# A change to a kernel

A Trainium2 kernel in Tile for eight cores. Each change is traced through the code before it is run; then its result is given, and at the end why.

## The inputs

From the reference program:

~~~python
D_MODEL = 1024
BATCH = 1
SEQ = 256
DEPTH = 1
DEC_BATCH = 1
DEC_SEQ = 2048
PAST_LEN = 256
GRID_W = 64
N_HEADS_A = 8
HEAD_DIM = 64
W_A = N_HEADS_A * HEAD_DIM
W_B = 512
CONV_K = 31
CONV_PAD = CONV_K // 2
WIN_R_MAX = 8
WIN_C = 16
EPS = 1e-6
PROJ_SPLITS = (W_A, 2 * W_A, 3 * W_A, 4 * W_A, 4 * W_A + 2 * W_B, 4 * W_A + 3 * W_B)
D_IN = 4 * W_A + 3 * W_B + 2 * D_MODEL
kernel_name = "gated_natten_conformer_prefix_diffusion"
_drawn_inputs = setup_float32
def setup_float32(seed: int = 0) -> dict:
    key = jax.random.key(0)
    ks = jax.random.split(key, 20)
    n = jax.random.normal
    f32 = jnp.float32
    return {
        "x_prompt": n(ks[0], (BATCH, SEQ, D_MODEL), f32),
        "x_sample": n(ks[1], (DEC_BATCH, DEC_SEQ, D_MODEL), f32),
        "cache_k": n(ks[2], (DEC_BATCH, DEPTH, PAST_LEN, N_HEADS_A, HEAD_DIM), f32),
        "cache_v": n(ks[3], (DEC_BATCH, DEPTH, PAST_LEN, N_HEADS_A, HEAD_DIM), f32),
        "c": n(ks[4], (DEC_BATCH, D_MODEL), f32),
        "c_ctx": n(ks[5], (D_MODEL,), f32),
        "rms_g": 1.0 + 0.1 * n(ks[6], (DEPTH, D_MODEL), f32),
        "w_ada": 0.5 * D_MODEL ** -0.5 * n(ks[7], (DEPTH, D_MODEL, 3 * D_MODEL), f32),
        "b_ada": 0.01 * n(ks[8], (DEPTH, 3 * D_MODEL), f32),
        "w_in": D_MODEL ** -0.5 * n(ks[9], (DEPTH, D_MODEL, D_IN), f32),
        "b_in": 0.01 * n(ks[10], (DEPTH, D_IN), f32),
        "rel_bias": 0.1 * n(ks[11], (DEPTH, N_HEADS_A, 2 * WIN_R_MAX - 1, 2 * WIN_C - 1), f32),
        "dw_w": CONV_K ** -0.5 * n(ks[12], (DEPTH, CONV_K, W_B), f32),
        "dw_b": 0.01 * n(ks[13], (DEPTH, W_B), f32),
        "ln_g": 1.0 + 0.1 * n(ks[14], (DEPTH, W_B), f32),
        "ln_b": 0.01 * n(ks[15], (DEPTH, W_B), f32),
        "w_proj_a": W_A ** -0.5 * n(ks[16], (DEPTH, W_A, D_MODEL), f32),
        "w_proj_b": W_B ** -0.5 * n(ks[17], (DEPTH, W_B, D_MODEL), f32),
        "w_out": D_MODEL ** -0.5 * n(ks[18], (DEPTH, D_MODEL, D_MODEL), f32),
        "final_g": 1.0 + 0.1 * n(ks[19], (D_MODEL,), f32),
    }
def setup_float32(seed=0):
    import zlib
    import numpy as np
    out = dict(_drawn_inputs(seed))
    spreads = {}
    factors = {'cache_k': 8.0,
     'cache_v': 7.398,
     'b_ada': 4.474,
     'b_in': 6.309,
     'rel_bias': 64.0,
     'dw_b': 8.0,
     'ln_g': 7.644,
     'ln_b': 64.0}
    for name, (base, spread) in spreads.items():
        noise = np.random.default_rng([zlib.crc32(name.encode()), seed]).standard_normal(out[name].shape)
        drawn = base * np.exp(spread * noise) if base else spread * noise
        out[name] = __import__('jax').numpy.asarray(drawn.astype(out[name].dtype))
    for name, factor in factors.items():
        out[name] = (out[name] * factor).astype(out[name].dtype)
    return out
def setup_inputs():
    return {k: jnp.asarray(v).astype(jnp.bfloat16) for k, v in setup_float32(0).items()}
~~~

## The kernel

This version passes the check below. Parts that the changes do not touch are left out, as marked.

~~~python
import concourse.bass as bass
import concourse.tile as tile
from concourse import mybir
from concourse.expressions_rust import smax, smin
from concourse.replica_groups import get_cc_xor_peer_info
BF = mybir.dt.bfloat16
F32 = mybir.dt.float32
I32 = mybir.dt.int32
AF = mybir.ActivationFunctionType
OP = mybir.AluOpType
AX = mybir.AxisListType
ALL = ("core_a", "core_b", "hbm")
GROUPS = [list(range(8))]
NEG = -1.0e30
EPS = 1e-6
KW = (0, 8, 24, 32)
def input_shard_spec():
    return {
        "w_ada": (None, None, ALL),
        "b_ada": (None, ALL),
        "rel_bias": (None, ALL, None, None),
        "cache_k": (None, None, None, ALL, None),
        "cache_v": (None, None, None, ALL, None),
    }
def kernel(tc, ins, outs):
    from contextlib import ExitStack
    with ExitStack() as ctx:
        _body(ctx, tc, ins, outs)
def _body(ctx, tc, ins, outs):
    nc = tc.nc
    V, S, P, T = nc.vector, nc.scalar, nc.gpsimd, nc.tensor
    ET = mybir.EngineType
    one = ctx.enter_context(tc.sbuf_pool(name="one", bufs=1))
    wp = ctx.enter_context(tc.sbuf_pool(name="wp", bufs=7))
    wk = ctx.enter_context(tc.sbuf_pool(name="wk", bufs=2))
    ps = ctx.enter_context(tc.psum_pool(name="ps", bufs=2))
    SYNC = mybir.DependencyInfo(mybir.DependencyClass.Sync, mybir.DependencyReason.DATA)
    def after(inst, dep):
        tc.add_manual_dep(inst.ins, dep.ins.name, SYNC, reason="bus order")
    def st(shape, dt, name, tag=None):
        return one.tile(shape, dt, name=name, tag=tag or name)
    def mm_ps(name="mmps"):
        return ps.tile([128, 512], F32, name=name, tag="mm", bufs=2)
    def s_ps(shape, dt, name="sps"):
        return ps.tile(shape, dt, name=name, tag="s", bufs=2)
    def pt_ps(shape, dt, name="ptps"):
        return ps.tile(shape, dt, name=name, tag="pt", bufs=1)
    def o_ps(shape, dt, name="ops"):
        return ps.tile(shape, dt, name=name, tag="o", bufs=1)
# ... lines 50 to 54 left out
    def wchunk(c0, name, dep=None):
        t = wp.tile([128, 8, 512], BF, name=name, tag="w")
        d = nc.sync.dma_start(out=t[:], in_=w_in_v[:, :, c0:c0 + 512])
        if dep is not None:
            after(d, dep)
        return t
    man = tc.manual_schedule()
    man.__enter__()
    modall = st([128, 8, 6], F32, "modall")
    modcc = tc.collective(replica_groups=GROUPS, shared_outs=[modall[:]], sems=1)
    cc = modcc.__enter__()
    rows = st([96, 128], BF, "rows")
    nc.sync.dma_start(out=rows[0:8, :], in_=ins["c"][0].rearrange("(k p) -> k p", p=128))
    nc.sync.dma_start(out=rows[8:16, :], in_=ins["c_ctx"][:].rearrange("(k p) -> k p", p=128))
    wada = st([128, 8, 384], BF, "wada", "tc")
    nc.sync.dma_start(out=wada[:], in_=ins["w_ada"][0].rearrange("(k p) n -> p k n", p=128))
    ident = st([128, 128], BF, "ident")
    V.memset(ident[:], 0.0)
# ... lines 73 to 81 left out
    S.dma_start(out=rows[16:19, :], in_=ins["b_ada"][0].rearrange("(k p) -> k p", p=128))
    S.dma_start(out=rows[19:27, :], in_=ins["rms_g"][0].rearrange("(k p) -> k p", p=128))
    wz = wk.tile([128, 1536], BF, name="wz", tag="sb", bufs=2)
    V.memset(wz[:, 0:640], 0.0)
    VC = st([128, 2, 65], BF, "VC")
# ... lines 87 to 91 left out
    for i in range(2):
        nc.sync.dma_start(out=xs[:, i, :], in_=xs_in[bass.ds(pid * 256 + 128 * i, 128), :])
    w_v = wp.tile([128, 8, 512], BF, name="w_v", tag="w")
    nc.sync.dma_start(out=w_v[:, 0:4, :], in_=w_in_v[:, 0:4, 1024:1536])
    xh = st([128, 1024], BF, "xh", "tx")
    V.memset(xh[32:64, :], 0.0)
# ... lines 98 to 102 left out
    tpad = nc.dram_tensor("tpad", [872], BF)
    nc.sync.dma_start(out=tpad[264:729].unsqueeze(0), in_=ins["rel_bias"][0, 0].rearrange("a b -> (a b)").unsqueeze(0))
    nc.sync.dma_start(out=tpad[0:264].unsqueeze(0), in_=zrow[:, 0:264])
    nc.sync.dma_start(out=tpad[729:872].unsqueeze(0), in_=zrow[:, 0:143])
    L = st([128, 640], BF, "L")
    nh = st([128, 3], F32, "nh")
# ... lines 109 to 123 left out
    S.dma_start(out=rows[27:35, :].rearrange("k (a p) -> k a p", a=2),
                in_=b_in[0:1024].rearrange("(a k p) -> k a p", a=2, p=64))
    S.dma_start(out=rows[35:71, :], in_=b_in[1024:5632].rearrange("(k p) -> k p", p=128))
    S.dma_start(out=rows[71:75, :], in_=ins["dw_b"][0].rearrange("(k p) -> k p", p=128))
    S.dma_start(out=rows[75:79, :], in_=ins["ln_g"][0].rearrange("(k p) -> k p", p=128))
    S.dma_start(out=rows[79:83, :], in_=ins["ln_b"][0].rearrange("(k p) -> k p", p=128))
    hc = st([128, 16], F32, "hc")
    V.tensor_scalar(hc[:], pv[:, 0:16], 0.5, None, OP.mult)
    sc = st([128, 2, 8], BF, "sc")
    V.scalar_tensor_tensor(sc[:].rearrange("p a b -> p (a b)"), th[:], 1.0, hc[:], OP.add, OP.mult)
    vecA = st([128, 27], F32, "vecA")
    pvb = s_ps([128, 128], BF, "pvb")
    T.transpose(pvb[:, 0:27], rows[0:27, :], ident[0:27, 0:27])
    V.tensor_copy(vecA[:], pvb[:, 0:27])
    def heat(n):
        ph = mm_ps("ph")
        for _ in range(n):
            T.matmul(ph[:], lhsT=wz[:, 0:128], rhs=wz[:, 128:640], start=True, stop=True)
    heat(6)
    pmod = pt_ps([128, 3, 2], F32, "pmod")
# ... lines 144 to 148 left out
    i_mod = V.tensor_tensor(modm[:], pmod[:], vecA[:, 16:19].unsqueeze(2).to_broadcast([128, 3, 2]), OP.add)
    inc = cc.remote_dma_broadcast_einops(modall[:], modm[:].rearrange("p a b -> p (a b)"),
                                         remote_sem=cc.sems[0], repeat="R p f -> S p R f")
    cc.wait_inc(cc.sems[0], inc, acquire=[modall[:]])
    modcc.__exit__(None, None, None)
    heat(13)
    after(nc.sync.dma_start(out=w_v[:, 4:8, :], in_=w_in_v[:, 4:8, 1024:1536]), i_mod)
    nc.sync.dma_start(out=L[:], in_=bass.AP(tpad[:].tensor, 0, [[31, 8], [1, 16], [1, 640]]))
    dwv = ins["dw_w"][0]
    nc.sync.dma_start(out=dwr[0:7, :, :], in_=dwv[0:28, :].rearrange("(a s) c -> a s c", s=4))
    nc.sync.dma_start(out=dwr[7:8, 0:3, :], in_=dwv[28:31, :].unsqueeze(0))
    w_q = wchunk(0, "w_q")
    w_k = wchunk(512, "w_k")
    ckt = st([128, 2, 2, 64], BF, "ckt")
    nc.sync.dma_start(out=ckt[:, :, 0, :], in_=ins["cache_k"][0, 0, :, 0, :].rearrange("(a p) d -> p a d", p=128))
    nc.sync.dma_start(out=VC[:, :, 0:64], in_=ins["cache_v"][0, 0, :, 0, :].rearrange("(a p) d -> p a d", p=128))
    def junk_t():
        return wk.tile([128, 1024], BF, name="junk", tag="pr", bufs=2)
# ... lines 167 to 178 left out
    for i in order:
        n = 94 if i == 2 else 128
        V.tensor_scalar(xn[0:n, i, :], xsrc[i], rstd[0:n, i:i + 1], None, OP.mult)
    pxs = [s_ps([128, 4, 512], BF, "px"), s_ps([128, 4, 512], BF, "px"),
           ps.tile([128, 1, 512], BF, name="px", tag="mm", bufs=2)]
    pxk = [(0, 0), (0, 1), (0, 2), (0, 3), (2, 0), (1, 0), (1, 1), (1, 2)]
    korder = (0, 5, 1, 2, 6, 3, 7, 4)
    for i in order:
        for k in korder:
            px, kk = pxs[pxk[k][0]], pxk[k][1]
            ksl = slice(128 * k, 128 * k + 128)
            if i < 2:
                T.transpose(px[:, kk, 62:318].rearrange("p (i r c) -> p r i c", i=2, c=32)[:, 2 * i:2 * i + 2],
                            xn[:, i, ksl], ident[:])
            else:
                T.transpose(px[:, kk, 0:62], xn[0:62, 2, ksl], ident[0:62, 0:62])
                T.transpose(px[:, kk, 318:348], xn[64:94, 2, ksl], ident[64:94, 64:94])
# ... lines 196 to 198 left out
                    pattern=[[0, 8], [-1, 16]], channel_multiplier=1)
    P.affine_select(out=cm[:, 0], in_=cm[:, 0], compare_op=OP.is_ge, fill=NEG, base=8,
                    pattern=[[1, 32]], channel_multiplier=-1)
    P.affine_select(out=cm[:, 0, 16:32], in_=cm[:, 0, 16:32], compare_op=OP.is_ge, fill=NEG, base=7 - 16,
                    pattern=[[-1, 16]], channel_multiplier=1)
    P.affine_select(out=cm[:, 1], in_=cm[:, 1], compare_op=OP.is_ge, fill=NEG, base=0,
                    pattern=[[1, 32]], channel_multiplier=-1)
    P.affine_select(out=cm[:, 1], in_=cm[:, 1], compare_op=OP.is_ge, fill=NEG, base=15,
                    pattern=[[-1, 32]], channel_multiplier=1)
    P.affine_select(out=cm[:, 2, 0:16], in_=cm[:, 2, 0:16], compare_op=OP.is_ge, fill=NEG, base=-8,
                    pattern=[[1, 16]], channel_multiplier=-1)
    P.affine_select(out=cm[:, 2], in_=cm[:, 2], compare_op=OP.is_ge, fill=NEG, base=23,
                    pattern=[[-1, 32]], channel_multiplier=1)
    for rt, lo, n, base, step, cmul in ((0, 0, 16, 15, 16, -1), (0, 0, 16, 112, -16, 1),
                                        (1, 0, 16, 15, 16, -1), (1, 12, 4, 112, -16, 1),
                                        (2, 4, 4, 15 - 64, 16, -1), (2, 0, 16, 176, -16, 1)):
        P.affine_select(out=rm[:, rt, lo:lo + n], in_=rm[:, rt, lo:lo + n], compare_op=OP.is_ge, fill=NEG,
                        base=base + step * lo, pattern=[[step, n]], channel_multiplier=cmul)
    bias = st([128, 3, 3, 768], BF, "bias")
    ones = st([128, 128], BF, "ones")
    P.memset(ones[:], 1.0 / 512)
    I4 = st([128, 32], BF, "I4")
    P.tensor_tensor(I4[:], ident[:, 0:32], ident[:, 32:64], OP.add)
    P.tensor_tensor(I4[:], I4[:], ident[:, 64:96], OP.add)
    P.tensor_tensor(I4[:], I4[:], ident[:, 96:128], OP.add)
    mtab = st([128, 2, 8], F32, "mtab")
    P.memset(mtab[:], 1.0)
    P.memset(mtab[:, 0, 0:1], 0.0)
    P.memset(mtab[:, 1, 7:8], 0.0)
    mk = st([128, 2], F32, "mk")
    P.tensor_copy(mk[:, 0:1], mtab[:, 0, bass.ds(pid, 1)])
    P.tensor_copy(mk[:, 1:2], mtab[:, 1, bass.ds(pid, 1)])
    Lr = L[:]
    def bias_flip(ct, off, D, rts):
        pb = s_ps([128, 512], F32, "pb")
        u0 = off + 1 + 31 * (D + 1)
        view = bass.AP(Lr.tensor, Lr.offset + u0, [list(Lr.ap[0]), [31, 16], [1, 32]])
        T.matmul(pb[:], lhsT=flip[:], rhs=view, start=True, stop=True)
        for rt in rts:
            j0 = 0 if rt == 0 else 4
            dst = bias[:, rt, ct, 32 * j0:512]
            V.tensor_tensor(dst, pb[:, 32 * j0:512], dst, OP.add)
    def mask(ct):
        for rt in range(3):
            j0 = 0 if rt == 0 else 4
            P.tensor_tensor(bias[:, rt, ct, 32 * j0:512].rearrange("p (a b) -> p a b", b=32),
                            rm[:, rt, j0:16].unsqueeze(2).to_broadcast([128, 16 - j0, 32]),
                            cmr[:, ct, :].unsqueeze(1).to_broadcast([128, 16 - j0, 32]), OP.add)
    pcm = o_ps([128, 96], F32, "pcm")
    T.matmul(pcm[:], lhsT=repm[:].rearrange("p a b -> p (a b)"), rhs=cm[:].rearrange("p a b -> p (a b)"),
             start=True, stop=True)
    cmr = st([128, 3, 32], F32, "cmr")
    S.copy(cmr[:].rearrange("p a b -> p (a b)"), pcm[:])
# ... lines 252 to 256 left out
    for k in range(8):
        px, kk = pxs[pxk[k][0]], pxk[k][1]
        if k < 5:
            V.tensor_scalar(hT[:, k, 62:348], px[:, kk, 62:348], s1[:, k, 0:1], mod[:, k, 0:1], OP.mult, OP.add)
            V.tensor_scalar(hT[:, k, 0:62], px[:, kk, 0:62], s1[:, k, 1:2], mod[:, k, 1:2], OP.mult, OP.add)
        else:
            S.activation(hT[:, k, 62:348], px[:, kk, 62:348], AF.Identity, bias=mod[:, k, 0:1], scale=s1[:, k, 0:1])
            S.activation(hT[:, k, 0:62], px[:, kk, 0:62], AF.Identity, bias=mod[:, k, 1:2], scale=s1[:, k, 1:2])
    vecB = st([128, 56], F32, "vecB")
    hvec = st([128, 56], F32, "hvec")
# ... lines 267 to 279 left out
    V.tensor_copy(vecB[:], pv2[:, 27:83])
    V.tensor_scalar(hvec[:], vecB[:], 0.5, None, OP.mult)
    V.tensor_scalar(bqks[:], bqk, qks[:, 0:1], None, OP.mult)
    ghb = st([128, 8, 2], BF, "ghb")
    V.tensor_scalar(ghb[:], mod[:, 16:24, :], 0.5, None, OP.mult)
    man.__exit__(None, None, None)
    man = tc.manual_schedule(engines={ET.PE, ET.SP, ET.Pool})
    man.__enter__()
    RQK = st([128, 8, 288], BF, "RQK")
    RV = st([64, 8, 288], BF, "RV")
    VV = st([64, 8, 288], BF, "VV", "tb")
    QK = st([128, 8, 288], BF, "QK", "ta")
    KC = st([128, 256], BF, "KC")
    w4 = st([128, 128], BF, "w4")
    W4 = st([128, 128, 32], BF, "W4", "tw")
    a2a = tc.collective(replica_groups=GROUPS, shared_outs=[RQK[:], RV[:]], sems=2)
    cc = a2a.__enter__()
    flips = [(ct, off, D, rts) for ct, off in enumerate((15, 7, -1)) for D, rts in ((3, (0, 1)), (-1, (2,)))]
    def natural(dst, src):
        return ((dst[:, 0:256].rearrange("p (r i c) -> p i r c", r=4, i=2),
                 src[:, 32:288].rearrange("p (i r c) -> p i r c", i=2, r=4)),
                (dst[:, 256:288], src[:, 0:32]))
    for m in range(4):
        p = mm_ps()
        for n, k in enumerate(korder):
            T.matmul(p[:, 0:288], lhsT=w_v[:, k, 128 * m:128 * m + 128], rhs=hT[:, k, 30:318],
                     start=(n == 0), stop=(n == 7))
        for e in range(2):
            psl = slice(64 * e, 64 * e + 64)
            for dst, src in natural(VV[:, 2 * m + e, :], p[psl]):
                if m % 2 == 0:
                    i_v = V.tensor_scalar(dst, src, bv[psl, m:m + 1], None, OP.add)
                else:
                    i_v = S.activation(dst, src, AF.Identity, bias=bv[psl, m:m + 1])
    mask(0)
    iv = cc.remote_dma_broadcast_einops(RV[:], VV[:], remote_sem=cc.sems[1], rearrange="R p S f -> S p R f")
    ue = st([128, 4, 352], BF, "ue", "t1c")
    P.memset(ue[:, :, 348:352], 0.0)
    VW = st([128, 34, 65], BF, "VW", "tv")
# ... lines 319 to 330 left out
    P.tensor_copy(dwg[:].rearrange("p g s c -> p s g c"), dwr[:].rearrange("p s (g c) -> p s g c", c=32))
    P.memset(bias[:, :, :, 512:768], 0.0)
    mask(1)
    mask(2)
# ... lines 335 to 337 left out
    for h in range(8):
        p = mm_ps()
        for k in range(8):
            for a, wt in ((0, w_q), (1, w_k)):
                T.matmul(p[64 * a:64 * a + 64, 0:288], lhsT=wt[:, k, 64 * h:64 * h + 64],
                         rhs=hT[:, k, 30:318], start=(k == 0), stop=(k == 7), skip_group_check=True)
        for dst, src in natural(QK[:, h, :], p):
            if h % 2 == 0:
                V.tensor_scalar(dst, src, bqk[:, h:h + 1], qks[:, 0:1], OP.add, OP.mult)
            else:
                i_qk = S.activation(dst, src, AF.Identity, bias=bqks[:, h:h + 1], scale=qks[:, 0:1])
        if h == 4:
            pkc = o_ps([128, 2, 128], BF, "pkc")
# ... lines 351 to 358 left out
        if 2 <= h:
            bias_flip(*flips[h - 2])
    cc.wait_inc(cc.sems[1], iv, acquire=[RV[:]])
    VA = st([64, 34, 128], BF, "VA", "tg")
    VAw = VA[:, 0:32, :].rearrange("p (s w) (r c) -> p w s r c", w=4, c=32)
    for w in range(4):
        eng = V if w % 2 == 0 else P
        eng.tensor_copy(VAw[:, w], RV[:, :, 0:256].rearrange("p s (r c) -> p s r c", c=64)[:, :, :, KW[w]:KW[w] + 32])
    P.tensor_copy(VA[:, 32:34, :].rearrange("p a (s c) -> p (a s) c", c=32), RV[:, :, 256:288])
    iq = cc.remote_dma_broadcast_einops(RQK[:], QK[:], remote_sem=cc.sems[0], rearrange="R p S f -> S p R f")
    cc.wait_inc(cc.sems[0], iq, acquire=[RQK[:]])
    a2a.__exit__(None, None, None)
    Klo = st([64, 8, 288], BF, "Klo", "tc")
    w_za = wchunk(1536, "w_za", i_qk)
# ... lines 373 to 378 left out
    def proj(wt, m, lo, n):
        p = mm_ps()
        for k in range(8):
            T.matmul(p[:, 0:n], lhsT=wt[:, k, 128 * m:128 * m + 128], rhs=hT[:, k, lo:lo + n],
                     start=(k == 0), stop=(k == 7))
        return p
    def glu_b(ct):
        p = proj(w_gb, ct, 0, 348)
        S.activation(tg[:, ct, :], p[:, 0:348], AF.Tanh, bias=hbgb[:, ct:ct + 1], scale=0.5)
    def glu_a(ct):
        p = proj(w_ga, ct, 0, 348)
# ... lines 390 to 407 left out
    def late_loads():
        wg[1] = wchunk(3584 + 512, "w_g1")
        late["wpb"] = wpb = wp.tile([128, 4, 1024], BF, name="wpb", tag="w")
# ... lines 411 to 423 left out
        for i in range(2):
            t = wp.tile([128, 4, 1024], BF, name="wo%d" % i, tag="w")
            nc.sync.dma_start(out=t[:], in_=wo_v[:, 4 * i:4 * i + 4, :])
            wo.append(t)
        late["wpa"] = wpa = wp.tile([128, 4, 1024], BF, name="wpa", tag="w")
# ... lines 429 to 431 left out
    def silu_col(wt, m, bcols, hb, out):
        p = proj(wt, m, 30, 288)
        h = wk.tile([128, 288], BF, name="zh", tag="zh", bufs=2)
        V.tensor_scalar(h[:], p[:, 0:288], bcols[:, m:m + 1], 0.5, OP.add, OP.mult)
        t = wk.tile([128, 288], BF, name="zt", tag="zt", bufs=2)
        S.activation(t[:], h[:], AF.Tanh)
        if out is szb:
            V.scalar_tensor_tensor(out[:, m, :], t[:], 1.0, h[:], OP.add, OP.mult)
        else:
            for e in range(2):
                V.scalar_tensor_tensor(out[:, 2 * m + e, :], t[64 * e:64 * e + 64], 1.0, h[64 * e:64 * e + 64],
                                       OP.add, OP.mult)
# ... lines 444 to 457 left out
    def ln_mean():
        uc = cv["uc"]
        pm = mm_ps()
        for ct in range(4):
            T.matmul(pm[:, 0:288], lhsT=ones[:], rhs=uc[:, ct, :], start=(ct == 0), stop=(ct == 3))
        cv["dc"] = dc = st([128, 4, 288], BF, "dc", "t1b")
        V.tensor_tensor(dc[:], uc[:], pm[:, 0:288].unsqueeze(1).to_broadcast([128, 4, 288]), OP.subtract)
        cv["dq"] = dq = st([128, 4, 288], BF, "dq", "t1c")
        S.activation(dq[:], dc[:], AF.Square)
# ... lines 467 to 471 left out
    def ln_var():
        dq = cv["dq"]
        pvv = mm_ps()
        for i, (lo, hi) in enumerate(toks):
            for ct in range(4):
                T.matmul(pvv[0:hi - lo, i:i + 1], lhsT=dq[:, ct, lo:hi], rhs=ones[:, 0:1], start=(ct == 0),
                         stop=(ct == 3), skip_group_check=True)
        V.tensor_scalar(vs[:, 0:2], pvv[:, 0:2], EPS, None, OP.add)
        V.tensor_scalar(vs[0:32, 2:3], pvv[0:32, 2:3], EPS, None, OP.add)
        P.tensor_tensor(vs[:], vs[:], nh[:], OP.pow)
        P.tensor_copy(vhi[:, 0, :], vs[:])
        P.tensor_tensor(vhi[:, 1, :], vs[:], vhi[:, 0, :], OP.subtract)
# ... lines 484 to 496 left out
    def ln_act():
        vh = cv["vh"]
        cv["tv"] = tv = st([128, 4, 288], BF, "tv", "t1b")
        S.activation(tv[:], vh[:], AF.Tanh)
        V.tensor_tensor(vh[:], vh[:], szb[:], OP.mult)
    def ln_fin():
        V.scalar_tensor_tensor(yb[:], cv["tv"][:], 1.0, cv["vh"][:], OP.add, OP.mult)
    def gate(j):
        if j == 8:
            cv["tgt"] = st([128, 16, 288], BF, "tgt", "tg")
        p = proj(wg[j // 4], j % 4, 30, 288)
        S.activation(cv["tgt"][:, j, :], p[:, 0:288], AF.Tanh, bias=hbg[:, j:j + 1], scale=0.5)
    segs = ((0, 160), (160, 288))
    def proj_b(sg, o0, no):
        if sg == 0 and o0 == 0:
            cv["m2"] = st([128, 8, 288], BF, "m2")
        lo, hi = segs[sg]
        n = hi - lo
        p = mm_ps()
        for i in range(no):
            for k in range(4):
                T.matmul(p[:, n * i:n * i + n], lhsT=late["wpb"][:, k, 128 * (o0 + i):128 * (o0 + i) + 128],
                         rhs=yb[:, k, lo:hi], start=(k == 0), stop=(k == 3))
        V.scalar_tensor_tensor(cv["m2"][:, o0:o0 + no, lo:hi], cv["tgt"][:, 8 + o0:8 + o0 + no, lo:hi], 1.0,
                               p[:, 0:n * no].rearrange("p (a b) -> p a b", b=n), OP.add, OP.mult)
# ... lines 522 to 538 left out
    def scale_wout():
        wos["t"] = t = st([128, 8, 1024], BF, "wos", "tu")
        for k in range(8):
            P.tensor_tensor(t[:, k, :], late["wo"][k // 4][:, k % 4, :], gs[:], OP.mult)
    kvp = st([32, 1024], BF, "kvp")
    def kv_rows():
        psk = pt_ps([32, 512], BF, "psk")
        for h in range(8):
            T.transpose(psk[:, 64 * h:64 * h + 64], QK[64:128, h, 256:288], ident[64:128, 64:128])
        S.copy(kvp[:, 0:512], psk[:])
        psv = o_ps([32, 512], BF, "psv")
        for h in range(8):
            T.transpose(psv[:, 64 * h:64 * h + 64], VV[:, h, 256:288], ident[0:64, 0:64])
        V.tensor_copy(kvp[:, 512:1024], psv[:])
# ... lines 553 to 568 left out
    def fill(n=1):
        for _ in range(n):
            if fillers:
                fillers.pop()[1]()
    QP = st([64, 8, 32], BF, "QP")
    V.tensor_copy(QP[:], RQK[0:64, :, 256:288])
    KP = st([64, 8, 32], BF, "KP")
    V.tensor_copy(KP[:], RQK[64:128, :, 256:288])
    V.tensor_copy(Klo[:, :, 0:256], RQK[64:128, :, 0:256])
    QT = st([128, 4, 256], BF, "QT")
    for w in range(4):
        for half in range(2):
            src = RQK[0:64, 4 * half:4 * half + 4, 0:256].rearrange("p s (r c) -> p s r c", c=64)[:, :, :, 16 * w:16 * w + 16]
            dst = QT[64 * half:64 * half + 64, w, 0:256].rearrange("p (s r c) -> p s r c", s=4, r=4)
            if half == 0:
                P.tensor_copy(dst, src)
            else:
                V.tensor_copy(dst, src)
    P.tensor_tensor(W4[:], I4[:].unsqueeze(1).to_broadcast([128, 128, 32]),
# ... lines 588 to 591 left out
    for q in range(3):
        n = 16 if q < 2 else 2
        pvw = pt_ps([128, 16, 64], BF, "pvw")
        for i in range(n):
            T.transpose(pvw[:, i, :], VA[:, 16 * q + i, :], ident[0:64, 0:64])
        if q == 1:
            S.copy(VW[:, 16 * q:16 * q + n, 0:64], pvw[:, 0:n, :])
        else:
            V.tensor_copy(VW[:, 16 * q:16 * q + n, 0:64], pvw[:, 0:n, :])
        fill(1)
    OT = st([64, 2304], BF, "OT", "ta")
    OTs = [OT[:, 0:1280].rearrange("p (a f) -> p a f", a=8), OT[:, 1280:2304].rearrange("p (a f) -> p a f", a=8)]
    ROs = [st([64, 8, 160], BF, "RO0"), st([64, 8, 128], BF, "RO1")]
    tiles = [("p", 0), ("p", 1)]
    for w in range(4):
        for b0 in range(2):
            tiles += [(b0, w), (b0 + 2, w)]
    state = [None] * len(tiles)
    ons = {}
    def stage_s(pair):
        seqs, post = [], []
        for i in (2 * pair, 2 * pair + 1):
            b, w = tiles[i]
            sp = s_ps([128, 1024], F32, "sp")
            seq = []
            seqs.append(seq)
            if b == "p":
                seq.append((sp[:, 0:256], QP[:].rearrange("p a b -> p (a b)")[:, 128 * w:128 * w + 128],
                            KP[:].rearrange("p a b -> p (a b)")))
                post.append((i, sp, None))
                continue
            half = b // 2
            psl = slice(64 * half, 64 * half + 64)
            lhs = QT[psl, w, 128 * (b % 2):128 * (b % 2) + 128]
            kt = Klo[:] if half == 0 else RQK[64:128]
            if b == 0:
                s0, nb, c0 = 0, 3, 128
            elif b == 3:
                s0, nb, c0 = 5, 3, 128
            else:
                s0, nb, c0 = 2 * b - 1, 4, 0
            for j in range(nb):
                seq.append((sp[:, c0 + 128 * j:c0 + 128 * j + 128], lhs,
                            kt[:, s0 + j, 0:256].rearrange("p (r c) -> p r c", c=64)[:, :, KW[w]:KW[w] + 32]))
            seq.append((sp[:, 512:768], lhs, KC[psl, :]))
            post.append((i, sp, (s0, nb, c0)))
        for j in range(5):
            for seq in seqs:
                if j < len(seq):
                    T.matmul(seq[j][0], lhsT=seq[j][1], rhs=seq[j][2], start=True, stop=True)
        for i, sp, geo in post:
            b, w = tiles[i]
            pr = wk.tile([128, 768], BF, name="pr", tag="pr", bufs=2)
            nm = wk.tile([128, 1], F32, name="nm", tag="nm", bufs=3)
            if geo is None:
                V.tensor_reduce(nm[:], sp[:, 0:256], AX.X, OP.max, negate=True)
                S.activation(pr[:, 0:256], sp[:, 0:256], AF.Exp, bias=nm[:], scale=1.0)
                state[i] = (pr, [VW[:, 32, :], VW[:, 33, :]])
                continue
            s0, nb, c0 = geo
            rt = 1 if b == 0 else (2 if b == 3 else 0)
            cty = (0, 1, 1, 2)[w]
            sb = wk.tile([128, 768], F32, name="sb", tag="sb", bufs=2)
            V.tensor_tensor_reduce(sb[:, c0:768], sp[:, c0:768], bias[:, rt, cty, c0:768], -1.0, 3.0e38,
                                   OP.add, OP.min, nm[:])
            S.activation(pr[:, 0:768 - c0], sb[:, c0:768], AF.Exp, bias=nm[:], scale=-1.0)
            state[i] = (pr, [VW[:, 4 * (s0 + j) + w, :] for j in range(nb)] + [VC[:, 0, :], VC[:, 1, :]])
    def stage_t(i):
        pr, vb = state[i]
        nb = len(vb)
        ptp = pt_ps([128, 768], BF, "ptp") if i % 2 == 0 else ps.tile([128, 768], BF, name="ptp", tag="mm", bufs=2)
        for j in range(nb):
            T.transpose(ptp[:, 128 * j:128 * j + 128], pr[:, 128 * j:128 * j + 128], ident[:])
        pT = wk.tile([128, 768], BF, name="pT", tag="pT", bufs=2)
        if i % 2:
            V.tensor_copy(pT[:, 0:128 * nb], ptp[:, 0:128 * nb])
        else:
            S.copy(pT[:, 0:128 * nb], ptp[:, 0:128 * nb])
        state[i] = (pT, vb)
    pos = {}
    def stage_v(i):
        pT, vb = state[i]
        nb = len(vb)
        if i % 2 == 0:
            pos[i // 2] = ps.tile([128, 2, 128], F32, name="po", tag="o", bufs=1)
# ... lines 677 to 679 left out
        if i % 2:
            rc = wk.tile([128, 2], F32, name="rc", tag="rc", bufs=3)
            V.reciprocal(rc[:], po[:, :, 64])
            on = ons[i // 2] = wk.tile([128, 2, 64], BF, name="on", tag="on", bufs=2)
            V.tensor_tensor(on[:], po[:, :, 0:64], rc[:].unsqueeze(2).to_broadcast([128, 2, 64]), OP.mult)
    def stage_o(i):
        on = ons[i // 2]
        pot = ps.tile([128, 128], BF, name="pot", tag="o", bufs=1)
        T.transpose(pot[:], on[:].rearrange("p a b -> p (a b)"), ident[:])
        for e in range(2):
            b, w = tiles[i - 1 + e]
            src = pot[64 * e:64 * e + 64, :]
            if b == "p":
                src = src.rearrange("p (a b) -> p a b", a=4)
                dst = OTs[0][:, 4 * w:4 * w + 4, 0:32]
            else:
                src = src.rearrange("p (s r c) -> p s r c", s=2, r=4)
                o0 = 0 if w // 2 else 32
                dst = OTs[w // 2][:, 2 * b:2 * b + 2, o0:o0 + 128]
                dst = dst.rearrange("p s (r c) -> p s r c", c=32)[:, :, :, 16 * (w % 2):16 * (w % 2) + 16]
            S.copy(dst, src)
    n_p = len(tiles) // 2
    n_h = 4
    ya = st([128, 4, 288], BF, "ya", "szb")
    sze = sza[:].rearrange("p (m e) f -> p m e f", e=2)
    def gated(sg):
        lo, hi = segs[sg]
        ROe = ROs[sg][:].rearrange("p (m e) f -> p m e f", e=2)
        for e in range(2):
            V.tensor_tensor(ya[64 * e:64 * e + 64, :, lo:hi], ROe[:, :, e, :], sze[:, :, e, lo:hi], OP.mult)
    def proj_a(sg, o0, no):
        if sg == 0 and o0 == 0:
            cv["mT"] = st([128, 8, 288], BF, "mT", "tw")
        lo, hi = segs[sg]
        n = hi - lo
        p = mm_ps()
        for i in range(no):
            for k in range(4):
                T.matmul(p[:, n * i:n * i + n], lhsT=late["wpa"][:, k, 128 * (o0 + i):128 * (o0 + i) + 128],
                         rhs=ya[:, k, lo:hi], start=(k == 0), stop=(k == 3))
        m1 = wk.tile([128, 512], BF, name="m1", tag="m1", bufs=2)
        m1v = m1[:, 0:n * no].rearrange("p (a b) -> p a b", b=n)
        V.scalar_tensor_tensor(m1v, cv["tgt"][:, o0:o0 + no, lo:hi], 1.0,
                               p[:, 0:n * no].rearrange("p (a b) -> p a b", b=n), OP.add, OP.mult)
        V.tensor_tensor(cv["mT"][:, o0:o0 + no, lo:hi], m1v, cv["m2"][:, o0:o0 + no, lo:hi], OP.add)
    yp = st([128, 256], BF, "yp")
    acc = {}
    def res_in(c, pz):
        acc[c] = pz
        sel = identP[:, c // 2, :]
        for j in range(2):
            T.matmul(pz[64 * j:64 * j + 64, :], lhsT=sel, rhs=xs[:, c % 2, 512 * j:512 * j + 512],
                     start=True, stop=False, skip_group_check=True)
    def chunk_mm(c, ks):
        pz = acc[c]
        for k in ks:
            for j in range(2):
                T.matmul(pz[64 * j:64 * j + 64, :], lhsT=cv["mT"][:, k, 32 + 64 * c:96 + 64 * c],
                         rhs=wos["t"][:, k, 512 * j:512 * j + 512], start=False, stop=(k == 7), skip_group_check=True)
    def chunk_sq(c):
        s2 = acc["s", c] = wk.tile([128, 1], F32, name="s2", tag="s2", bufs=2)
        S.activation(junk_t()[:, 0:512], acc[c][:], AF.Square, accum_out=s2[:])
    def chunk_norm(c):
        psr = mm_ps("psr")
        T.matmul(psr[:, 0:1], lhsT=B2[:].rearrange("p a b -> p (a b)"), rhs=acc["s", c][:], start=True, stop=True)
        acc["r", c] = r2 = wk.tile([128, 1], F32, name="r2", tag="r2", bufs=2)
        V.tensor_scalar(r2[:], psr[:, 0:1], 1.0 / 1024, EPS, OP.mult, OP.add)
        P.tensor_tensor(r2[:], r2[:], nh[:, 0:1], OP.pow)
    def chunk_out(c):
        if c == 0:
            acc["ys"] = st([128, 4, 512], BF, "ys", "tb")
        acc["y", c] = acc["ys"][:, c, :]
        V.scalar_tensor_tensor(acc["y", c], acc[c][:], acc["r", c][:], late["fg"][:], OP.mult, OP.mult)
    def prompt_mm():
        pp = mm_ps()
        for k in range(8):
            for j in range(4):
                T.matmul(pp[32 * j:32 * j + 32, 0:256], lhsT=cv["mT"][:, k, 0:32],
                         rhs=late["wo"][k // 4][:, k % 4, 256 * j:256 * j + 256],
                         start=(k == 0), stop=(k == 7), skip_group_check=True)
        acc["p"] = pp
    def prompt_norm():
        pp = acc["p"]
        zp = acc["zp"] = st([128, 256], F32, "zp")
        V.tensor_tensor(zp[:], pp[:, 0:256], gp[:], OP.mult)
        V.tensor_tensor(zp[:], zp[:], late["xp2"][:], OP.add)
        ssp = st([128, 1], F32, "ssp")
        S.activation(junk_t()[:, 0:256], zp[:], AF.Square, accum_out=ssp[:])
        acc["ssp"] = ssp
    def prompt_rms():
        ssp = acc["ssp"]
        psp = mm_ps("psp")
        T.matmul(psp[:, 0:1], lhsT=B4[:].rearrange("p a b -> p (a b)"), rhs=ssp[:], start=True, stop=True)
        msp = st([128, 1], F32, "msp")
        V.tensor_scalar(msp[:], psp[:, 0:1], 1.0 / 1024, EPS, OP.mult, OP.add)
        rsp = st([128, 1], F32, "rsp")
        P.tensor_tensor(rsp[:], msp[:], nh[:, 0:1], OP.pow)
        acc["rsp"] = rsp
    def prompt_out():
        zp, rsp = acc["zp"], acc["rsp"]
        V.scalar_tensor_tensor(yp[:], zp[:], rsp[:], late["fgp"][:], OP.mult, OP.mult)
    def gather(cc, sends, first=False):
        for arm in tc.SwitchCoreId([ET.Pool]):
            r = arm.logical % 8
            if r:
                peer = get_cc_xor_peer_info(arm.logical, r, node_id_4=arm.node_id_4)
                for sem, dst, src, buf in sends:
                    cc.remote_dma(dst(r), src, remote_sem=cc.sems[sem], pid=peer.peer_pid,
                                  routing_id=peer.peer_routing_id, dma_engine_mask=peer.peer_dma_mask)
            else:
                if first:
                    cc.wait_entry_barrier(synchronizes=[sends[0][3]])
                inc = sum(bin(get_cc_xor_peer_info(arm.logical + q, q, node_id_4=arm.node_id_4).peer_dma_mask).count("1")
                          for q in range(1, 8))
                for sem, dst, src, buf in sends:
                    cc.wait_inc(cc.sems[sem], inc, acquire=[buf])
    def send_chunk(cc, c, ey, sems, first=False):
        y = acc["y", c]
        gather(cc, [(sems[j], lambda r, j=j: ey[64 * j:64 * j + 64, r, :], y[64 * j:64 * j + 64, :],
                     ey[64 * j:64 * j + 64]) for j in range(2)], first)
    spid = nc.sync.partition_id()
    apid = nc.partition_id([ET.SP, ET.Activation])
    def put_kv():
        with tc.If(spid == 0):
            for t, o in ((0, outs[2]), (1, outs[3])):
                ov = o[0, 0].rearrange("(b q) h d -> q b (h d)", q=128)
                fsl = slice(512 * t, 512 * t + 512)
                nc.sync.dma_start(out=ov[0:32, 0, :], in_=kvp[:, fsl])
                nc.sync.dma_start(out=ov[32:128, 0, :], in_=kvl[32:128, 0, fsl])
                nc.sync.dma_start(out=ov[:, 1, :], in_=kvl[:, 1, fsl])
    def put_prompt():
        with tc.If(spid == 0):
            nc.sync.dma_start(out=outs[0][0, 0:32, :].rearrange("p (j f) -> j p f", j=4), in_=yp[:])
            for j in range(4):
                fsl = slice(256 * j, 256 * j + 256)
                nc.sync.dma_start(out=outs[0][0, 32:256, fsl].rearrange("(r p) f -> p r f", p=32),
                                  in_=eyp[32 * j:32 * j + 32, 1:8, :])
    outv = outs[1][0].rearrange("(r h a i t) f -> i h a t r f", h=2, a=2, i=2, t=32)
    def put_own(c):
        with tc.If((spid if c < 2 else apid) == 0):
            for j in range(2):
                psl, fsl = slice(64 * j, 64 * j + 64), slice(512 * j, 512 * j + 512)
                (nc.sync if c < 2 else nc.scalar).dma_start(out=outv[c // 2, c % 2, :, :, 0, fsl], in_=acc["y", c][psl, :])
    def put_chunk(c, ey):
        with tc.If(spid == 0):
            for j in range(2):
                psl, fsl = slice(64 * j, 64 * j + 64), slice(512 * j, 512 * j + 512)
                for a in range(2):
                    nc.sync.dma_start(out=outv[c // 2, c % 2, a, :, 1:8, fsl],
                                      in_=ey[64 * j + 32 * a:64 * j + 32 * a + 32, 1:8, :])
    stage_s(0)
    fill(2)
    def pair(q, f):
        a, b = 2 * q, 2 * q + 1
        stage_t(a)
        f[0]()
        if q:
            stage_o(a - 1)
            if q - 1 == n_h:
                send_ro(0)
        stage_t(b)
        f[4]()
        if q + 1 < n_p:
            stage_s(q + 1)
        f[1]()
        stage_v(a)
        stage_v(b)
        f[2]()
        f[3]()
    def nop():
        pass
    def send_ro(i):
        if i == 0:
            blk = tc.collective(replica_groups=GROUPS, shared_outs=[ROs[0][:]], sems=1)
            c = blk.__enter__()
            n = c.remote_dma_broadcast_einops(ROs[0][:], OTs[0], remote_sem=c.sems[0], rearrange="R p S f -> S p R f")
            c.wait_inc(c.sems[0], n, acquire=[ROs[0][:]])
            blk.__exit__(None, None, None)
    for q in range(n_h + 1):
        left = 4 * (n_h + 1 - q)
        def f(left=left):
            goal = sum(w for w, _ in fillers) / state_left["n"]
            state_left["n"] -= 1
            got = 0
            while fillers and got + fillers[-1][0] / 2 <= goal:
                got += fillers[-1][0]
                fill()
        if q == 0:
            state_left = {"n": left}
        pair(q, [f] * 4 + [nop])
    fill(99)
    pb0 = [lambda o=o: proj_b(0, o[0], o[1]) for o in ((0, 3), (3, 3), (6, 2))]
    pa0 = [lambda o=o: proj_a(0, o[0], o[1]) for o in ((0, 3), (3, 3), (6, 2))]
    def more(n):
        def f():
            for _ in range(n):
                later.pop()()
        return f
    pair(5, [more(2), more(2), pb0[0], pb0[1], nop])
    pb0[2]()
    lnd = wp.tile([128, 2, 2048], BF, name="lnd", tag="w")
    kvl = lnd[:, 0, :].rearrange("p (a f) -> p a f", a=2)
    eyp = lnd[:, 1, :].rearrange("p (a f) -> p a f", a=8)
    ey0 = wp.tile([128, 8, 512], BF, name="ey0", tag="w")
    ey1 = wp.tile([128, 8, 512], BF, name="ey1", tag="w")
    blkB = tc.collective(replica_groups=GROUPS, shared_outs=[ROs[1][:], lnd[:], ey0[:], ey1[:]], sems=7)
    cB = blkB.__enter__()
    gather(cB, [(1, lambda r: kvl[32 * (r % 4):32 * (r % 4) + 32, r // 4, :], kvp[:], kvl)], True)
    put_kv()
    gated(0)
    pair(6, [more(2), more(2), nop, nop, nop])
    pa0[0]()
    pa0[1]()
    def chunk(c):
        res_in(c, s_ps([128, 512], F32, "pz"))
        chunk_mm(c, range(8))
        chunk_sq(c)
    def c0o():
        chunk_out(0)
        gather(cB, [(2, lambda r: ey0[:, r, :], acc["y", 0], ey0[:])])
        put_chunk(0, ey0)
    pair(7, [nop, lambda: proj_b(1, 0, 4), lambda: proj_b(1, 4, 4), nop, nop])
    stage_t(2 * n_p - 2)
    pa0[2]()
    stage_o(2 * n_p - 3)
    stage_t(2 * n_p - 1)
    res_in(0, s_ps([128, 512], F32, "pz"))
    stage_v(2 * n_p - 2)
    stage_v(2 * n_p - 1)
    man.__exit__(None, None, None)
    man = tc.manual_schedule()
    man.__enter__()
    prompt_mm()
    stage_o(2 * n_p - 1)
    n1 = cB.remote_dma_broadcast_einops(ROs[1][:], OTs[1], remote_sem=cB.sems[0], rearrange="R p S f -> S p R f")
    cB.wait_inc(cB.sems[0], n1, acquire=[ROs[1][:]])
    prompt_norm()
    chunk_mm(0, range(4))
    prompt_rms()
    prompt_out()
    gather(cB, [(3, lambda r: eyp[:, r, :], yp[:], eyp)])
    put_prompt()
    chunk_mm(0, range(4, 8))
    chunk_sq(0)
    res_in(1, s_ps([128, 512], F32, "pz"))
    chunk_mm(1, range(4))
    chunk_norm(0)
    chunk_out(0)
    send_chunk(cB, 0, ey0, (2, 5))
    put_own(0)
    put_chunk(0, ey0)
    gated(1)
    chunk_mm(1, range(4, 8))
    chunk_sq(1)
    res_in(2, pt_ps([128, 512], F32, "pz"))
    proj_a(1, 0, 4)
    chunk_norm(1)
    chunk_out(1)
    send_chunk(cB, 1, ey1, (4, 6))
    put_own(1)
    put_chunk(1, ey1)
    blkB.__exit__(None, None, None)
    proj_a(1, 4, 4)
    res_in(3, o_ps([128, 512], F32, "pz"))
    ey2 = wp.tile([128, 8, 512], BF, name="ey2", tag="w")
    ey3 = wp.tile([128, 8, 512], BF, name="ey3", tag="w")
    with tc.collective(replica_groups=GROUPS, shared_outs=[ey2[:], ey3[:]], sems=4) as cC:
        chunk_mm(2, range(8))
        chunk_sq(2)
        chunk_mm(3, range(4))
        for c, ey in ((2, ey2), (3, ey3)):
            chunk_norm(c)
            chunk_out(c)
            send_chunk(cC, c, ey, (2 * c - 4, 2 * c - 3), c == 2)
            if c == 2:
                chunk_mm(3, range(4, 8))
                chunk_sq(3)
            put_own(c)
            put_chunk(c, ey)
    man.__exit__(None, None, None)
~~~

## The check

Each version is built for the chip and then run in the instruction-level simulator with its race detector on. The run must end, and the outputs must be finite and agree with the reference within bounds. A version can fail by a data race, a semaphore race, a deadlock, NaN or inf, wrong values, a read of memory that it has not written, or a refusal by the build. The simulator fills memory that was never written with NaN and refuses most reads of bytes that still belong to an earlier tile. Tile gives a tile its slot at its first write; tiles of one tag take their slots in the order in which the code first writes them, while other ready work may be reordered; a deadlock over slots is found when the kernel is built.

## Change 1, to the kernel above

~~~diff
--- before.py
+++ after.py
@@ -214,7 +214,7 @@
                                         (2, 4, 4, 15 - 64, 16, -1), (2, 0, 16, 176, -16, 1)):
         P.affine_select(out=rm[:, rt, lo:lo + n], in_=rm[:, rt, lo:lo + n], compare_op=OP.is_ge, fill=NEG,
                         base=base + step * lo, pattern=[[step, n]], channel_multiplier=cmul)
-    bias = st([128, 3, 3, 768], BF, "bias")
+    bias = st([128, 3, 3, 768], BF, "bias", "bias")
     ones = st([128, 128], BF, "ones")
     P.memset(ones[:], 1.0 / 512)
     I4 = st([128, 32], BF, "I4")
@@ -740,7 +740,7 @@
         s2 = acc["s", c] = wk.tile([128, 1], F32, name="s2", tag="s2", bufs=2)
         S.activation(junk_t()[:, 0:512], acc[c][:], AF.Square, accum_out=s2[:])
     def chunk_norm(c):
-        psr = mm_ps("psr")
+        psr = mm_ps("psr") if c == 0 else s_ps([128, 512], F32, "psr")
         T.matmul(psr[:, 0:1], lhsT=B2[:].rearrange("p a b -> p (a b)"), rhs=acc["s", c][:], start=True, stop=True)
         acc["r", c] = r2 = wk.tile([128, 1], F32, name="r2", tag="r2", bufs=2)
         V.tensor_scalar(r2[:], psr[:, 0:1], 1.0 / 1024, EPS, OP.mult, OP.add)
@@ -778,25 +778,30 @@
     def prompt_out():
         zp, rsp = acc["zp"], acc["rsp"]
         V.scalar_tensor_tensor(yp[:], zp[:], rsp[:], late["fgp"][:], OP.mult, OP.mult)
-    def gather(cc, sends, first=False):
+    sent = {}
+    def gather(cc, sends, local=None, last=None):
         for arm in tc.SwitchCoreId([ET.Pool]):
             r = arm.logical % 8
             if r:
                 peer = get_cc_xor_peer_info(arm.logical, r, node_id_4=arm.node_id_4)
                 for sem, dst, src, buf in sends:
                     cc.remote_dma(dst(r), src, remote_sem=cc.sems[sem], pid=peer.peer_pid,
+                                  local_sem=None if local is None else cc.sems[local],
                                   routing_id=peer.peer_routing_id, dma_engine_mask=peer.peer_dma_mask)
+                if local is not None:
+                    n = bin(peer.peer_dma_mask).count("1") * len(sends)
+                    sent[r] = sent.get(r, 0) + n
+                if last:
+                    cc.wait_inc(cc.sems[local], sent[r], acquire_for_writing=last, block_collective=True)
             else:
-                if first:
-                    cc.wait_entry_barrier(synchronizes=[sends[0][3]])
                 inc = sum(bin(get_cc_xor_peer_info(arm.logical + q, q, node_id_4=arm.node_id_4).peer_dma_mask).count("1")
                           for q in range(1, 8))
                 for sem, dst, src, buf in sends:
                     cc.wait_inc(cc.sems[sem], inc, acquire=[buf])
-    def send_chunk(cc, c, ey, sems, first=False):
-        y = acc["y", c]
-        gather(cc, [(sems[j], lambda r, j=j: ey[64 * j:64 * j + 64, r, :], y[64 * j:64 * j + 64, :],
-                     ey[64 * j:64 * j + 64]) for j in range(2)], first)
+    def send_chunk(c):
+        y, ey = acc["y", c], eys[c]
+        gather(cB, [(3 + 2 * c + j, lambda r, j=j: ey[64 * j:64 * j + 64, r, :], y[64 * j:64 * j + 64, :],
+                     ey[64 * j:64 * j + 64]) for j in range(2)], local=2, last=[acc["ys"][:], yp[:]] if c == 3 else None)
     spid = nc.sync.partition_id()
     apid = nc.partition_id([ET.SP, ET.Activation])
     def put_kv():
@@ -805,8 +810,8 @@
                 ov = o[0, 0].rearrange("(b q) h d -> q b (h d)", q=128)
                 fsl = slice(512 * t, 512 * t + 512)
                 nc.sync.dma_start(out=ov[0:32, 0, :], in_=kvp[:, fsl])
-                nc.sync.dma_start(out=ov[32:128, 0, :], in_=kvl[32:128, 0, fsl])
-                nc.sync.dma_start(out=ov[:, 1, :], in_=kvl[:, 1, fsl])
+                nc.sync.dma_start(out=ov[32:128, 0, :], in_=lnds["kv"][32:128, 0, fsl])
+                nc.sync.dma_start(out=ov[:, 1, :], in_=lnds["kv"][:, 1, fsl])
     def put_prompt():
         with tc.If(spid == 0):
             nc.sync.dma_start(out=outs[0][0, 0:32, :].rearrange("p (j f) -> j p f", j=4), in_=yp[:])
@@ -820,7 +825,8 @@
             for j in range(2):
                 psl, fsl = slice(64 * j, 64 * j + 64), slice(512 * j, 512 * j + 512)
                 (nc.sync if c < 2 else nc.scalar).dma_start(out=outv[c // 2, c % 2, :, :, 0, fsl], in_=acc["y", c][psl, :])
-    def put_chunk(c, ey):
+    def put_chunk(c):
+        ey = eys[c]
         with tc.If(spid == 0):
             for j in range(2):
                 psl, fsl = slice(64 * j, 64 * j + 64), slice(512 * j, 512 * j + 512)
@@ -848,13 +854,17 @@
         f[3]()
     def nop():
         pass
+    lnds = {}
     def send_ro(i):
-        if i == 0:
-            blk = tc.collective(replica_groups=GROUPS, shared_outs=[ROs[0][:]], sems=1)
-            c = blk.__enter__()
-            n = c.remote_dma_broadcast_einops(ROs[0][:], OTs[0], remote_sem=c.sems[0], rearrange="R p S f -> S p R f")
-            c.wait_inc(c.sems[0], n, acquire=[ROs[0][:]])
-            blk.__exit__(None, None, None)
+        lnds["t"] = lnd = wp.tile([128, 2, 2048], BF, name="lnd", tag="w")
+        lnds["kv"] = kvl = lnd[:, 0, :].rearrange("p (a f) -> p a f", a=2)
+        blk = tc.collective(replica_groups=GROUPS, shared_outs=[ROs[0][:], lnd[:]], sems=2)
+        c = blk.__enter__()
+        n = c.remote_dma_broadcast_einops(ROs[0][:], OTs[0], remote_sem=c.sems[0], rearrange="R p S f -> S p R f")
+        c.wait_inc(c.sems[0], n, acquire=[ROs[0][:]])
+        gather(c, [(1, lambda r: kvl[32 * (r % 4):32 * (r % 4) + 32, r // 4, :], kvp[:], kvl)])
+        put_kv()
+        blk.__exit__(None, None, None)
     for q in range(n_h + 1):
         left = 4 * (n_h + 1 - q)
         def f(left=left):
@@ -877,29 +887,18 @@
         return f
     pair(5, [more(2), more(2), pb0[0], pb0[1], nop])
     pb0[2]()
-    lnd = wp.tile([128, 2, 2048], BF, name="lnd", tag="w")
-    kvl = lnd[:, 0, :].rearrange("p (a f) -> p a f", a=2)
-    eyp = lnd[:, 1, :].rearrange("p (a f) -> p a f", a=8)
-    ey0 = wp.tile([128, 8, 512], BF, name="ey0", tag="w")
-    ey1 = wp.tile([128, 8, 512], BF, name="ey1", tag="w")
-    blkB = tc.collective(replica_groups=GROUPS, shared_outs=[ROs[1][:], lnd[:], ey0[:], ey1[:]], sems=7)
-    cB = blkB.__enter__()
-    gather(cB, [(1, lambda r: kvl[32 * (r % 4):32 * (r % 4) + 32, r // 4, :], kvp[:], kvl)], True)
-    put_kv()
     gated(0)
     pair(6, [more(2), more(2), nop, nop, nop])
     pa0[0]()
     pa0[1]()
-    def chunk(c):
-        res_in(c, s_ps([128, 512], F32, "pz"))
-        chunk_mm(c, range(8))
-        chunk_sq(c)
-    def c0o():
-        chunk_out(0)
-        gather(cB, [(2, lambda r: ey0[:, r, :], acc["y", 0], ey0[:])])
-        put_chunk(0, ey0)
     pair(7, [nop, lambda: proj_b(1, 0, 4), lambda: proj_b(1, 4, 4), nop, nop])
     stage_t(2 * n_p - 2)
+    lnd = lnds["t"]
+    eyp = lnd[:, 1, :].rearrange("p (a f) -> p a f", a=8)
+    eys = [wp.tile([128, 8, 512], BF, name="ey%d" % c, tag="w") for c in range(3)]
+    eys.append(st([128, 8, 512], BF, "ey3", "bias"))
+    blkB = tc.collective(replica_groups=GROUPS, shared_outs=[ROs[1][:], lnd[:]] + [e[:] for e in eys], sems=11)
+    cB = blkB.__enter__()
     pa0[2]()
     stage_o(2 * n_p - 3)
     stage_t(2 * n_p - 1)
@@ -914,46 +913,44 @@
     n1 = cB.remote_dma_broadcast_einops(ROs[1][:], OTs[1], remote_sem=cB.sems[0], rearrange="R p S f -> S p R f")
     cB.wait_inc(cB.sems[0], n1, acquire=[ROs[1][:]])
     prompt_norm()
-    chunk_mm(0, range(4))
+    chunk_mm(0, range(6))
     prompt_rms()
     prompt_out()
-    gather(cB, [(3, lambda r: eyp[:, r, :], yp[:], eyp)])
+    gather(cB, [(1, lambda r: eyp[:, r, :], yp[:], eyp)], local=2)
     put_prompt()
-    chunk_mm(0, range(4, 8))
+    chunk_mm(0, range(6, 8))
     chunk_sq(0)
     res_in(1, s_ps([128, 512], F32, "pz"))
     chunk_mm(1, range(4))
+    gated(1)
     chunk_norm(0)
     chunk_out(0)
-    send_chunk(cB, 0, ey0, (2, 5))
+    send_chunk(0)
     put_own(0)
-    put_chunk(0, ey0)
-    gated(1)
+    put_chunk(0)
     chunk_mm(1, range(4, 8))
     chunk_sq(1)
     res_in(2, pt_ps([128, 512], F32, "pz"))
     proj_a(1, 0, 4)
     chunk_norm(1)
     chunk_out(1)
-    send_chunk(cB, 1, ey1, (4, 6))
+    send_chunk(1)
     put_own(1)
-    put_chunk(1, ey1)
-    blkB.__exit__(None, None, None)
+    put_chunk(1)
     proj_a(1, 4, 4)
     res_in(3, o_ps([128, 512], F32, "pz"))
-    ey2 = wp.tile([128, 8, 512], BF, name="ey2", tag="w")
-    ey3 = wp.tile([128, 8, 512], BF, name="ey3", tag="w")
-    with tc.collective(replica_groups=GROUPS, shared_outs=[ey2[:], ey3[:]], sems=4) as cC:
+    if True:
         chunk_mm(2, range(8))
         chunk_sq(2)
         chunk_mm(3, range(4))
-        for c, ey in ((2, ey2), (3, ey3)):
+        for c in (2, 3):
             chunk_norm(c)
             chunk_out(c)
-            send_chunk(cC, c, ey, (2 * c - 4, 2 * c - 3), c == 2)
+            send_chunk(c)
             if c == 2:
                 chunk_mm(3, range(4, 8))
                 chunk_sq(3)
             put_own(c)
-            put_chunk(c, ey)
+            put_chunk(c)
+    blkB.__exit__(None, None, None)
     man.__exit__(None, None, None)
~~~

### Trace

1. The hunks in order.
 - `bias` gets its tag named outright.
 - `chunk_norm` takes `psr` from PSUM tag "s" when c is 1 to 3.
 - `gather` loses `first` and its entry barrier, and gains `local` and `last`, a build-time dict `sent` and one `wait_inc` with `acquire_for_writing`.
 - `send_chunk` uses `cB`, sems 3+2c+j, and local sem 2.
 - `put_kv` reads `lnds["kv"]`, and `put_chunk` reads `eys[c]`.
 - `send_ro` allocates `lnd` (tag "w"), opens a block with 2 sems, and does the kv gather and `put_kv`.
 - The old blkB opening after pair 5 goes. A new one with 11 sems stands after `stage_t(16)`, with `ey0..ey2` in "w" and `ey3` in tag "bias".
 - `chunk_mm(0)` splits 6+2, `gated(1)` moves up, block cC goes, and blkB closes last.

2. Does `ey3` fit and come after `bias`? `bias` is 3·3·768·2 = 13824 bytes per partition and `ey3` is 8·512·2 = 8192, so the slot does not grow. `bias` is last read by `V.tensor_tensor_reduce(... bias[:, rt, cty, c0:768] ...)` in `stage_s`. There are 2+16 = 18 tiles, so `n_p` = 9. `pair(7)` calls `stage_s(8)`, the last one. The new block is entered after `pair(7)`, and `ey3` is first named there. No later line reads `bias`. The release needs only Vector work whose inputs (PE scores of tiles 16 and 17) stand earlier in PE order.

3. Are there 7 slots for tag "w"? At the new blkB, `wo0` and `wo1` are live (`prompt_mm` reads them), as are `wpa` (`proj_a(1,..)`) and `lnd`: 4. `wpb` is last read by `proj_b(1, 4, 4)`, run as f[2] of `pair(7)`, before the block. Adding `ey0`, `ey1`, `ey2` gives 7, which exactly fits. Could a gate weight still be live? The old code opened a block on `lnd`, `ey0`, `ey1` before pair 6 with `wpb`, `wo0`, `wo1`, `wpa` live, and pair 6 still ran `more(2)` twice. The new block opens after pair 6, and no `more` or `fill` follows its opening, so no gate weight is read after it. No eighth tile follows from the printed lines.

4. `lnd` is now taken earlier, in the middle of pair 5. `send_ro(0)` runs when `q - 1 == n_h`, so q=5, after `stage_t(10)`, f[0] = `more(2)` and `stage_o(9)`. Four weights plus `lnd` make 5, leaving two slots for tiles that the remaining `more(2)` of the pair may still read. What `later` holds is left out. At most two items remain before the point where the old block stood, and one gate reads one `wg` chunk, so two gates read at most two chunks. That stays within 7.

5. Is `kvp` written before the earlier gather? `kv_rows` writes it, but its place among the fillers is left out. It reads `QK[64:128, h, 256:288]`, and `QK` has tag "ta", which `OT` takes over at its first write, in `stage_o(1)` of pair 1. A `kv_rows` after pair 1 would keep `QK` in that slot while `OT`'s first write waits for it, a slot deadlock with the PE order fixed, so in the order of the passing code it stands no later than pair 1. Pair 5 is later. Closed by the tag "ta" on `OT`.

6. kv indices for r=1: `kvl[32:64, 0, :]`. For r=4: `kvl[0:32, 1, :]`. For r=7: `kvl[96:128, 1, :]`. `put_kv` reads [32:128, 0] and [:, 1]; own rows come from `kvp`. Every byte read has a sender. The wait on sem 1 with `acquire=[buf]` precedes `put_kv`, and sems=2 covers indices 0 and 1.

7. Entry barriers removed: may a peer write core 0 before it is ready? The old `first` wait stood where a gather opened a block and core 0 sent nothing. In `send_ro` the first traffic is now `remote_dma_broadcast_einops(ROs[0]...)`, sent by all eight cores; in blkB it is the broadcast to `ROs[1]`. Each gather follows its broadcast on the Pool queue. The `send_ro` block already ran a broadcast with no explicit barrier, and its shared outputs now list `lnd[:]`. cC and its first wait vanish together, and `ey2`, `ey3` are listed in blkB. The old opening of cC also ordered reuse of slots; here the opening of blkB, which lists `ey0..ey3`, does that.

8. `lnd` appears in two blocks. The first writes half 0, the second half 1 through `eyp`. Core 0 reads half 0 in `put_kv` before the second block opens on `lnd[:]`, and blkB traffic touches only `lnd[:, 1, :]`. The halves are disjoint bytes.

9. Receive sems in blkB: 0 for RO1, 1 for prompt, 2 local, chunk 0 → 3,4, chunk 1 → 5,6, chunk 2 → 7,8, chunk 3 → 9,10. The largest is 10 of 11. Each receive sem gets one transfer from each of 7 peers and one wait for their sum, so increments of different transfers cannot stand in for each other.

10. Local sem 2, with m = popcount of core r's mask. Prompt adds m to `sent[r]`; chunks 0 to 3 add 2m each: m, 3m, 5m, 7m, 9m. Only c=3 passes `last`, and waits for 9m after nine sends. A partial count is never waited on. Core 0 neither sends nor waits on it. Would the dict over-count? It would if the switch made several arms with equal `arm.logical % 8`. With the eight cores of `GROUPS`, r runs 0..7 once. The printed lines do not show more arms, though `% 8` and `node_id_4` leave a doubt. The Trainium skill does not say how `local_sem` counts; the code assumes the mask's popcount, as for the remote side.

11. PSUM tag "s" has 2 slots: `pz0` and `pz1` hold both. `psr` for c=1 needs `pz0` gone. Its last reader is `chunk_out(0)`, issued before `chunk_norm(1)`, and no PE work after that matmul is needed for it. `psr` for c=2 needs `psr1` or `pz1` free; `tensor_scalar` of `chunk_norm(1)` has read the former. For c=3 likewise. For c=0 both slots are busy, and the code uses "mm" there. `pz2` is in "pt" and `pz3` in "o". No cycle.

12. Does `start=True` on `psr` damage an open sum? As the Trainium skill states in "PSUM — Partial Sum Buffer", the clear covers the written bank and quadrants. Live tiles have separate slots, so `pz2` and `pz3` keep their bits.

13. `chunk_mm(0, range(6))` then `range(6, 8)`: all k 0..7 once, stop at 7. `prompt_rms` lies between but writes an "mm" tile.

14. `gated(1)` moved before `chunk_norm(0)`: it reads `ROs[1]` after the sem 0 acquire and writes `ya` columns 160:288. `proj_a(1,..)` follows later, and `proj_a(0,..)` reads 0:160. The Vector order holds no dependency backward.

15. Names: `lnds` is set before pair 0 runs; `eyp`, `eys`, `cB` are bound before the first call that uses them. The deleted `chunk` and `c0o` have no caller. `yp` and `acc["ys"]` exist at c=3.

16. Weighing: no fault follows from the printed lines. The riskiest new access is the peers' write into `ey3` over `bias`, closed by the last `stage_s(8)` in `pair(7)` before blkB opens with `ey3` in its shared outputs. The remaining doubt is the count in `sent[r]`, which would hang at the last wait if arms repeat. The forecast is a pass.

Verdict before the run: it passes the check (chance of passing: 77 in 100).

### Result

The version deadlocked.

~~~text
concourse.bass_interp.DeadlockException: Deadlock detected!
 Core 3 deadlocked waiting for Sem104 (collective_3_88), sem=16 is_ge 96 in instruction I-23222
 Core 3 deadlocked waiting for Sem97 (barrier_Pool_Activation_PE_DVE_SP_release), sem=0 is_ge 1 in instruction I-18112
~~~

## Trying a fix

Steps 10 and 16 named it: `sent[r]` grows in every arm with that remainder. With sixteen engines, four arms per remainder would give 480 wanted, 144 sent. The count must advance once per gather, outside the arms.

~~~diff
--- before.py
+++ after.py
@@ -779,6 +779,8 @@
         zp, rsp = acc["zp"], acc["rsp"]
         V.scalar_tensor_tensor(yp[:], zp[:], rsp[:], late["fgp"][:], OP.mult, OP.mult)
-    sent = {}
+    sent = []
     def gather(cc, sends, local=None, last=None):
+        if local is not None:
+            sent.append(len(sends))
         for arm in tc.SwitchCoreId([ET.Pool]):
             r = arm.logical % 8
@@ -789,9 +791,7 @@
                                   local_sem=None if local is None else cc.sems[local],
                                   routing_id=peer.peer_routing_id, dma_engine_mask=peer.peer_dma_mask)
-                if local is not None:
-                    n = bin(peer.peer_dma_mask).count("1") * len(sends)
-                    sent[r] = sent.get(r, 0) + n
                 if last:
-                    cc.wait_inc(cc.sems[local], sent[r], acquire_for_writing=last, block_collective=True)
+                    n = bin(peer.peer_dma_mask).count("1") * sum(sent)
+                    cc.wait_inc(cc.sems[local], n, acquire_for_writing=last, block_collective=True)
             else:
                 inc = sum(bin(get_cc_xor_peer_info(arm.logical + q, q, node_id_4=arm.node_id_4).peer_dma_mask).count("1")
~~~

The list gains 1 for the prompt and 2 for each of four chunks, so each arm waits for nine times the popcount of its own mask, however many arms the switch builds. No tile or semaphore is added. The risks are that `local_sem` gains something other than the popcount, or that the hang hid a race around `lnd` or `ey3`. A pass is likelier than not. Chance of passing: 77 in 100.

The patched version passed the check.

The pass confirms the over-count: with one arm per `r` the patch would announce the same totals. It cures the fault, keeping the Pool wait and giving up nothing; no chip ran it. It does not confirm "480 wanted, 144 sent": popcount and arm count are guesses. "The count must advance" outside is too strong: a total per arm would serve. "each arm waits": arms with `r` 0 do not.

## Why change 1 failed

The rule comes from the code: a total awaited on a core's own sends may hold only increments made on the path that the core executes. A core with `r` other than 0 makes 1 + 4·2 = 9 sends that count on local sem 2, so 9 times its mask's popcount is due. Before the change `gather` had no local count, and `inc` was recomputed inside each arm with `r` 0, so nothing passed between arms. A chip would hang too, since no increment exists to meet the wait (not run).

The trace in hindsight. Step 10 went wrong. It asked the right question, then wrote "With the eight cores of `GROUPS`, r runs 0..7 once" and took the wait as 9m. That assumed one arm per core of the group. The printed code spoke against it: `arm.logical % 8` is pointless if `arm.logical` is already 0 to 7, and `node_id_4=arm.node_id_4` suggests that arms also differ by node. `inc` is recomputed inside each arm with `r` 0, while `sent` alone carries state from arm to arm. Tracing two arms of equal `r` and equal popcount m through `sent.get(r, 0) + n` gives 2m after the prompt gather, against m real increments. Step 16 kept this as a remaining doubt but still forecast a pass. Step 9's "one transfer from each of 7 peers" is false for sem 0, where the broadcast counts all eight senders; that decides nothing here.

Step 7 closed the removed barrier partly on what the `send_ro` block "already ran", which is a resemblance and no proof. Step 5 could not see the order of the fillers, but its deduction from `OT` taking over tag "ta" in code that passes holds, since a `kv_rows` after pair 1 would be a slot deadlock. The patched version keeps the code of both steps, so neither hides a fault that the check reports.

To carry over. When a change adds a build-time counter updated inside the arms of a core switch and waits for it, check that arms which no single core executes together cannot add to the same total. A total for the core's own sends must hold only the increments of the arms that this core executes, one in each switch.
